# A change to a kernel

A Trainium2 kernel in Tile for eight cores. Each change is traced through the code before it is run; then its result is given, and at the end why.

## The inputs

From the reference program:

~~~python
D_MODEL = 1024
BATCH = 1
SEQ = 128
DEPTH = 1
DEC_BATCH = 1
DEC_SEQ = 1024
PAST_LEN = 128
GRID_W = 64
F_WIDTH = D_MODEL
F_GROUPS = 4
F_GROUP_W = F_WIDTH // F_GROUPS
D_INNER = 2 * D_MODEL
SSD_HEAD_DIM = 64
SSD_HEADS = D_INNER // SSD_HEAD_DIM
SSD_GROUPS = 8
D_STATE = 128
CONV_K = 3
CONV_DIM = D_INNER + 2 * SSD_GROUPS * D_STATE
CHUNK = 128
EPS = 1e-6
IN_WIDTH = 2 * F_WIDTH + D_INNER + CONV_DIM + 2 * SSD_HEADS + 2 * D_MODEL
kernel_name = "hybrid_fnet_ssd_prefix_diffusion_step"
_drawn_inputs = setup_float32
def setup_float32(seed: int = 0) -> dict:
    key = jax.random.key(0)
    ks = jax.random.split(key, 26)
    nrm = lambda k, shape, s: jax.random.normal(k, shape, jnp.float32) * s
    def dt_bias(k):
        u = jax.random.uniform(k, (DEPTH, SSD_HEADS), jnp.float32)
        dt0 = jnp.exp(u * (math.log(0.1) - math.log(0.001)) + math.log(0.001))
        return dt0 + jnp.log(-jnp.expm1(-dt0))
    st_shape = (DEC_BATCH, DEPTH, SSD_HEADS, SSD_HEAD_DIM, D_STATE)
    return {
        "x_prompt": nrm(ks[0], (BATCH, SEQ, D_MODEL), 1.0),
        "x_sample": nrm(ks[1], (DEC_BATCH, DEC_SEQ, D_MODEL), 1.0),
        "c": nrm(ks[2], (DEC_BATCH, D_MODEL), 1.0),
        "state_ssd_fwd": nrm(ks[3], st_shape, 0.05),
        "state_ssd_bwd": nrm(ks[4], st_shape, 0.05),
        "c_ctx": nrm(ks[5], (D_MODEL,), 1.0),
        "ada_w": nrm(ks[6], (DEPTH, D_MODEL, 3 * D_MODEL), 0.5 * D_MODEL ** -0.5),
        "ada_b": nrm(ks[7], (DEPTH, 3 * D_MODEL), 0.02),
        "pre_norm_w": 1.0 + nrm(ks[8], (DEPTH, D_MODEL), 0.1),
        "post_norm_w": 1.0 + nrm(ks[9], (DEPTH, D_MODEL), 0.1),
        "w_in": nrm(ks[10], (DEPTH, D_MODEL, IN_WIDTH), D_MODEL ** -0.5),
        "conv_w": nrm(ks[11], (DEPTH, CONV_K, CONV_DIM), CONV_K ** -0.5),
        "conv_b": nrm(ks[12], (DEPTH, CONV_DIM), 0.02),
        "dt_bias_fwd": dt_bias(ks[13]),
        "dt_bias_bwd": dt_bias(ks[14]),
        "a_log_fwd": jnp.log(jax.random.uniform(ks[15], (DEPTH, SSD_HEADS), jnp.float32, 1.0, 16.0)),
        "a_log_bwd": jnp.log(jax.random.uniform(ks[16], (DEPTH, SSD_HEADS), jnp.float32, 1.0, 16.0)),
        "d_skip": 1.0 + nrm(ks[17], (DEPTH, SSD_HEADS), 0.1),
        "ssd_norm_w": 1.0 + nrm(ks[18], (DEPTH, D_INNER), 0.1),
        "fnet_w": nrm(ks[19], (DEPTH, F_WIDTH, F_WIDTH), F_WIDTH ** -0.5),
        "w_branch_f": nrm(ks[20], (DEPTH, F_WIDTH, D_MODEL), F_WIDTH ** -0.5),
        "w_branch_s": nrm(ks[21], (DEPTH, D_INNER, D_MODEL), D_INNER ** -0.5),
        "w_out": nrm(ks[22], (DEPTH, D_MODEL, D_MODEL), D_MODEL ** -0.5),
    }
def setup_float32(seed=0):
    import zlib
    import numpy as np
    out = dict(_drawn_inputs(seed))
    spreads = {}
    factors = {}
    for name, (base, spread) in spreads.items():
        noise = np.random.default_rng([zlib.crc32(name.encode()), seed]).standard_normal(out[name].shape)
        drawn = base * np.exp(spread * noise) if base else spread * noise
        out[name] = __import__('jax').numpy.asarray(drawn.astype(out[name].dtype))
    for name, factor in factors.items():
        out[name] = (out[name] * factor).astype(out[name].dtype)
    return out
def setup_inputs():
    return {k: jnp.asarray(v).astype(jnp.bfloat16) for k, v in setup_float32(0).items()}
~~~

## The kernel

This version passes the check below.

~~~python
import numpy as np
import ml_dtypes
import concourse.bass as bass
from concourse import mybir
from concourse.libnrt import PhysicalAddress, get_dma_mask_from_physical, logical_to_physical_core_id
F32 = mybir.dt.float32
BF = mybir.dt.bfloat16
ACT = mybir.ActivationFunctionType
OP = mybir.AluOpType
GROUPS = [list(range(8))]
EPS = 1e-6
ENG = mybir.EngineType
def input_shard_spec():
    return {}
def _bf(a):
    return np.ascontiguousarray(a).astype(ml_dtypes.bfloat16)
def _tables():
    i = np.arange(128)
    ident = np.eye(128)
    le = (i[:, None] <= i[None, :]).astype(np.float64)
    ge = (i[:, None] >= i[None, :]).astype(np.float64)
    gt = (i[:, None] > i[None, :]).astype(np.float64)
    lt = (i[:, None] < i[None, :]).astype(np.float64)
    ones = np.ones((128, 128))
    lp = 2 * np.pi * ((i[:, None] * i[None, :]) % 128) / 128
    np_ = 1.0 / np.sqrt(128 * 256)
    consts = np.stack([ident, le, ge, gt, lt, ones, np.cos(lp) * np_, -np.sin(lp) * np_], axis=1)
    w = np.arange(256)
    cs = np.zeros((2, 256, 129))
    for h in range(2):
        k = 64 * h + np.arange(64)
        th = 2 * np.pi * ((w[:, None] * k[None, :]) % 256) / 256
        cs[h, :, 0:64] = np.cos(th)
        cs[h, :, 64] = np.cos(2 * np.pi * ((w * (128 + 64 * h)) % 256) / 256)
        cs[h, :, 65:129] = np.sin(th)
    cs8 = np.stack([cs[g % 2] for g in range(8)])
    t, u = np.arange(1024), np.arange(576)
    th = 2 * np.pi * ((4 * (t // 64)[:, None] * (u // 64)[None, :] + (t % 64)[:, None] * (u % 64)[None, :]) % 64) / 64
    n = 1.0 / 512
    tab = np.stack([np.cos(th) * n, -np.sin(th) * n])
    return _bf(consts), _bf(cs8), _bf(tab)
def kernel(tc, ins, outs):
    nc = tc.nc
    v, a, g, pe, sy = nc.vector, nc.scalar, nc.gpsimd, nc.tensor, nc.sync
    consts_np, cs_np, tab_np = _tables()
    consts_d = nc.inline_tensor(consts_np, name="k_consts")
    cs_d = nc.inline_tensor(cs_np, name="k_cs")
    tab_d = nc.inline_tensor(tab_np, name="k_tab")
    pid = sy.partition_id()
    win = ins["w_in"][0].rearrange("(k p) n -> p k n", p=128)
    ncd = nc.allow_non_contiguous_dma(reason="narrow weight columns")
    with ncd, tc.sbuf_pool(name="sb", bufs=1) as sb, tc.psum_pool(name="ps", bufs=1) as ps:
        def T(shape, name, tag=None, dtype=BF, bufs=1):
            return sb.tile(list(shape), dtype, name=name, tag=tag or name, bufs=bufs)
        def mmt(dtype=F32, shape=(128, 512)):
            return ps.tile(list(shape), dtype, name="mm", tag="mm", bufs=3)
        def tpt(shape):
            return ps.tile(list(shape), BF, name="tp", tag="tp", bufs=1)
        def load(t, src):
            sy.dma_start(out=t, in_=src)
        def gather0(bufs, pieces):
            with tc.collective(replica_groups=GROUPS, shared_outs=bufs, sems=len(pieces), alternate_barrier_sems=True) as cc:
                for arm in tc.SwitchCoreId([ENG.Pool], n=256):
                    rank = arm.logical % 8
                    base = arm.logical - rank
                    phys = [logical_to_physical_core_id(base + r, arm.node_id_4, trn_type="TRN2") for r in range(8)]
                    masks_ = [get_dma_mask_from_physical(p, phys[0]) for p in phys]
                    if rank:
                        pa = PhysicalAddress.from_phys(phys[0])
                        for i, (dst, src, _) in enumerate(pieces):
                            cc.remote_dma(dst(rank), src, remote_sem=cc.sems[i], pid=pa.pnc, routing_id=pa.rid, dma_engine_mask=masks_[rank])
                    else:
                        cc.wait_entry_barrier(synchronizes=bufs)
                        total = sum(bin(m_).count("1") for m_ in masks_[1:])
                        for i, (_, _, buf) in enumerate(pieces):
                            cc.wait_inc(cc.sems[i], total, acquire=[buf])
        cst = T([128, 8, 128], "cst")
        ident = cst[:, 0, :]
        masks = cst[:, 1:3, :]
        ones = cst[:, 5, :]
        hT = T([128, 8, 1152], "hT")
        ada_all = T([128, 8, 6], "ada_all", dtype=F32)
        s1 = T([128, 8, 2], "s1", dtype=F32)
        sh = T([128, 8, 2], "sh", dtype=F32)
        xT = T([128, 4, 1152], "xT")
        xdt = T([128, 9, 2, 256], "xdt")
        Bt = T([128, 9, 128], "Bt")
        sz = T([128, 9, 256], "sz")
        dt = T([128, 9, 8], "dt", dtype=F32)
        da = T([128, 9, 8], "da")
        ecs = T([128, 9, 8], "ecs", dtype=F32)
        cd = T([128, 9, 8], "cd", dtype=F32)
        nh = T([128, 16], "nh", dtype=F32)
        parf = T([128, 64], "parf", dtype=F32)
        v.memset(nh[:], -0.5)
        xall = T([128, 9, 1024], "xall", "A")
        xsrc = [ins["x_sample"][0, 128 * t:128 * t + 128, :] for t in range(8)] + [ins["x_prompt"][0]]
        crow = T([16, 128], "crow")
        load(cst[:, 0:1, :], consts_d[:, 0:1, :])
        load(crow[0:8, :], ins["c"][0].rearrange("(k p) -> k p", p=128))
        load(crow[8:16, :], ins["c_ctx"].rearrange("(k p) -> k p", p=128))
        for t in range(2):
            load(xall[:, t, :], xsrc[t])
        adw = T([128, 8, 384], "adw", "T6")
        load(adw[:], ins["ada_w"][0].rearrange("(k p) n -> p k n", p=128)[:, :, bass.ds(pid * 384, 384)])
        adr = T([3, 128], "adr")
        load(adr[:], ins["ada_b"][0, bass.ds(pid * 384, 384)].rearrange("(j p) -> j p", p=128))
        for t in range(2, 5):
            load(xall[:, t, :], xsrc[t])
        prow = T([34, 128], "prow")
        load(prow[0:8, :], ins["pre_norm_w"][0].rearrange("(k p) -> k p", p=128))
        load(prow[8:16, :], ins["post_norm_w"][0].rearrange("(k p) -> k p", p=128))
        ss = T([128, 9], "ss", dtype=F32)
        rs = T([128, 9], "rs", dtype=F32)
        ms = T([128, 9], "ms", dtype=F32)
        dg = T([128, 9, 128], "dg", "lA")
        def stat(t):
            jk = T([128, 1024], "jk", "T2", bufs=4)
            if t % 2 == 0:
                a.activation(jk[:], xall[:, t, :], ACT.Square, accum_out=ss[:, t:t + 1])
            else:
                v.tensor_tensor_reduce(out=jk[:], in0=xall[:, t, :], in1=xall[:, t, :], scale=1.0, scalar=0.0, op0=OP.mult, op1=OP.add, accum_out=ss[:, t:t + 1])
        def rstd(t0, t1_):
            sl_ = slice(t0, t1_)
            v.tensor_scalar(out=ms[:, sl_], in0=ss[:, sl_], scalar1=1.0 / 1024, scalar2=EPS, op0=OP.mult, op1=OP.add)
            g.tensor_tensor(out=rs[:, sl_], in0=ms[:, sl_], in1=nh[:, 0:t1_ - t0], op=OP.pow)
        def diag(t0, t1_):
            for t in range(t0, t1_):
                v.tensor_scalar(out=dg[:, t, :], in0=ident, scalar1=rs[:, t:t + 1], scalar2=None, op0=OP.mult)
        def xpose(k, t0, t1_, cnd):
            m = mmt()
            for t in range(t0, t1_):
                pe.matmul(m[:, 128 * (t - t0):128 * (t - t0) + 128], lhsT=xall[:, t, 128 * k:128 * k + 128], rhs=dg[:, t, :], start=True, stop=True)
            o = hT[:, k, 128 * t0:128 * t1_]
            i_ = m[:, 0:128 * (t1_ - t0)]
            if k % 2 == 0:
                a.activation(o, i_, ACT.Identity, scale=s1[:, k, cnd:cnd + 1], bias=sh[:, k, cnd:cnd + 1])
            else:
                v.tensor_scalar(out=o, in0=i_, scalar1=s1[:, k, cnd:cnd + 1], scalar2=sh[:, k, cnd:cnd + 1], op0=OP.mult, op1=OP.add)
        raws = {}
        segs = ((0, 512, 1), (512, 512, 513), (1024, 128, 1027))
        def xbc(blk, sg_):
            if sg_ == 0:
                raw = T([128, 1156], "raw", bufs=2)
                v.memset(raw[:, 0:1], 0.0)
                v.memset(raw[:, 1025:1027], 0.0)
                v.memset(raw[:, 1155:1156], 0.0)
                raws[blk] = raw
            lo, n, o = segs[sg_]
            m = mmt()
            for k in range(8):
                pe.matmul(m[:, 0:n], lhsT=wx[:, k, 128 * blk:128 * blk + 128], rhs=hT[:, k, lo:lo + n], start=k == 0, stop=k == 7)
            a.copy(raws[blk][:, o:o + n], m[:, 0:n])
        hrow = T([1, 20], "hrow")
        def late_params():
            tp = tpt((128, 34))
            pe.transpose(tp[:, 0:34], prow[0:34, :], ident[0:34, 0:34])
            v.tensor_copy(out=parf[:, 16:18], in_=tp[:, 16:18])
            v.tensor_scalar(out=parf[:, 18:34], in0=tp[:, 18:34], scalar1=0.5, scalar2=None, op0=OP.mult)
            m = ps.tile([128, 512], F32, name="sc", tag="y", bufs=2)
            pe.matmul(m[:, 0:20], lhsT=ones[0:1, :], rhs=hrow[:], start=True, stop=True)
            v.tensor_copy(out=parf[:, 34:54], in_=m[:, 0:20])
        with tc.manual_schedule(engines={ENG.DVE, ENG.Activation, ENG.PE}):
            th = T([128, 16], "th", dtype=F32)
            cps = tpt((128, 16))
            pe.transpose(cps[:], crow[:], ident[0:16, 0:16])
            a.activation(th[:], cps[:], ACT.Tanh, scale=0.5)
            sc_c = T([128, 2, 8], "sc_c")
            t1 = T([128, 16], "t1", dtype=F32)
            v.scalar_tensor_tensor(out=t1[:], in0=th[:], scalar=1.0, in1=cps[:], op0=OP.add, op1=OP.mult)
            v.tensor_scalar(out=sc_c[:].rearrange("p c k -> p (c k)"), in0=t1[:], scalar1=0.5, scalar2=None, op0=OP.mult)
            stat(0)
            stat(1)
            ap_ = mmt()
            for j in range(3):
                for k in range(8):
                    pe.matmul(ap_[:, 2 * j:2 * j + 2], lhsT=adw[:, k, 128 * j:128 * j + 128], rhs=sc_c[:, :, k], start=k == 0, stop=k == 7)
            tp = tpt((128, 4))
            pe.transpose(tp[:, 0:3], adr[:], ident[0:3, 0:3])
            adb = T([128, 3], "adb", dtype=F32)
            v.tensor_copy(out=adb[:], in_=tp[:, 0:3])
            ada = T([128, 3, 2], "ada", dtype=F32)
            v.tensor_tensor(out=ada[:], in0=ap_[:, 0:6].rearrange("p (j c) -> p j c", j=3), in1=adb[:].unsqueeze(2).broadcast_to([128, 3, 2]), op=OP.add)
            with tc.collective(replica_groups=GROUPS, shared_outs=[ada_all[:]], sems=1) as cc:
                inc = cc.remote_dma_broadcast_einops(ada_all[:], ada[:].rearrange("p j c -> p (j c)"), remote_sem=cc.sems[0], repeat="R p f -> S p R f")
                cc.wait_inc(cc.sems[0], inc, acquire=[ada_all[:]])
            v.tensor_copy(out=xall[:, 5:9, 0:1].rearrange("p t o -> p (t o)"), in_=ada[:].rearrange("p j c -> p (j c)")[:, 0:4])
            wx = T([128, 8, 512], "wx", "T8")
            wdt = T([128, 8, 8], "wdt")
            load(xall[:, 5, :], xsrc[5])
            load(xall[:, 6, :], xsrc[6])
            load(wx[:, :, 256:384], win[:, :, bass.ds(pid * 128 + 6144, 128)])
            load(xall[:, 7, :], xsrc[7])
            load(xall[:, 8, :], xsrc[8])
            load(wx[:, :, 0:256], win[:, :, bass.ds(pid * 256 + 4096, 256)])
            load(wdt[:, :, 0:4], win[:, :, bass.ds(pid * 4 + 8192, 4)])
            load(wdt[:, :, 4:8], win[:, :, bass.ds(pid * 4 + 8224, 4)])
            for o, n in ((0, "dt_bias_fwd"), (4, "dt_bias_bwd"), (8, "a_log_fwd"), (12, "a_log_bwd"), (16, "d_skip")):
                load(hrow[:, o:o + 4], ins[n][:, bass.ds(pid * 4, 4)])
            load(cst[:, 1:8, :], consts_d[:, 1:8, :])
            load(wx[:, :, 384:512], win[:, :, bass.ds(pid * 128 + 7168, 128)])
            load(prow[16:18, :], ins["ssd_norm_w"][0, bass.ds(pid * 256, 256)].rearrange("(b p) -> b p", p=128))
            cw, cb = ins["conv_w"][0], ins["conv_b"][0]
            for b in range(2):
                load(prow[18 + 3 * b:21 + 3 * b, :], cw[:, bass.ds(pid * 256 + 128 * b, 128)])
            load(prow[24:27, :], cw[:, bass.ds(pid * 128 + 2048, 128)])
            load(prow[27:30, :], cw[:, bass.ds(pid * 128 + 3072, 128)])
            load(prow[30:32, :], cb[bass.ds(pid * 256, 256)].rearrange("(b p) -> b p", p=128))
            load(prow[32:33, :], cb[bass.ds(pid * 128 + 2048, 128)].unsqueeze(0))
            load(prow[33:34, :], cb[bass.ds(pid * 128 + 3072, 128)].unsqueeze(0))
            rstd(0, 2)
            stat(2)
            stat(3)
            diag(0, 2)
            rstd(2, 4)
            tp = tpt((128, 16))
            pe.transpose(tp[:, 0:16], prow[0:16, :], ident[0:16, 0:16])
            v.tensor_copy(out=parf[:, 0:16], in_=tp[:, 0:16])
            adv = ada_all[:].rearrange("p r (j c) -> p (r j) c", c=2)
            v.tensor_copy(out=sh[:], in_=adv[:, 0:8, :])
            v.scalar_tensor_tensor(out=s1[:], in0=adv[:, 8:16, :], scalar=1.0, in1=parf[:, 0:8].unsqueeze(2).broadcast_to([128, 8, 2]), op0=OP.add, op1=OP.mult)
            diag(2, 4)
            stat(4)
            for k in range(8):
                xpose(k, 0, 4, 0)
                if k == 3:
                    stat(5)
                    stat(6)
                    rstd(4, 6)
                if k == 5:
                    diag(4, 6)
                    stat(7)
                    stat(8)
                    rstd(6, 9)
            diag(6, 9)
            xbc(2, 0)
            for k in range(8):
                xpose(k, 4, 8, 0)
            xbc(0, 0)
            for k in range(8):
                xpose(k, 8, 9, 1)
            xbc(2, 1)
            xbc(2, 2)
            late_params()
        wz = T([128, 8, 256], "wz", "T4")
        load(wz[:], win[:, :, bass.ds(pid * 256 + 2048, 256)])
        wu = T([128, 8, 256], "wu", "T4a")
        load(wu[:], win[:, :, bass.ds((pid // 2) * 256, 256)])
        cs = T([128, 2, 129], "cs")
        load(cs[:], cs_d[bass.ds(pid, 1), :, :].rearrange("o (b p) n -> p (o b) n", p=128))
        st_in = T([128, 2, 2, 128], "st_in", "st")
        for d, n in enumerate(("state_ssd_fwd", "state_ssd_bwd")):
            load(st_in[:, d], ins[n][0, 0].rearrange("h p n -> (h p) n")[bass.ds(pid * 256, 256), :].rearrange("(b p) n -> p b n", p=128))
        dp = ps.tile([128, 9, 8], F32, name="sc", tag="y", bufs=2)
        for t in range(9):
            for k in range(8):
                pe.matmul(dp[:, t, :], lhsT=hT[:, k, 128 * t:128 * t + 128], rhs=wdt[:, k, :], start=k == 0, stop=k == 7)
        dr = T([128, 9, 8], "dr", dtype=F32)
        v.tensor_tensor(out=dr[:], in0=dp[:], in1=parf[:, 34:42].unsqueeze(1).broadcast_to([128, 9, 8]), op=OP.add)
        nx = T([128, 9, 8], "nx", dtype=F32)
        v.scalar_tensor_tensor(out=nx[:], in0=dr[:], scalar=-1.0, in1=dr[:], op0=OP.mult, op1=OP.min)
        ex = T([128, 9, 8], "ex", dtype=F32)
        a.activation(ex[:], nx[:], ACT.Exp)
        ln = T([128, 9, 8], "ln", dtype=F32)
        a.activation(ln[:], ex[:], ACT.Ln, bias=1.0)
        v.scalar_tensor_tensor(out=dt[:], in0=dr[:], scalar=0.0, in1=ln[:], op0=OP.max, op1=OP.add)
        ea = T([128, 8], "ea", dtype=F32)
        a.activation(ea[:], parf[:, 42:50], ACT.Exp)
        v.scalar_tensor_tensor(out=da[:], in0=dt[:], scalar=-1.0, in1=ea[:].unsqueeze(1).broadcast_to([128, 9, 8]), op0=OP.mult, op1=OP.mult)
        cp = ps.tile([128, 5, 72], F32, name="sc", tag="y", bufs=2)
        daf = da[:].rearrange("p c h -> p (c h)")
        for j, lm in enumerate((1, 2, 5, 3, 4)):
            pe.matmul(cp[:, j, :], lhsT=cst[:, lm, :], rhs=daf, start=True, stop=True)
        cpv = cp[:].rearrange("p j (c h) -> p j c h", h=8)
        edc = T([128, 9, 8], "edc", dtype=F32)
        a.activation(ecs[:, :, 0:4], cpv[:, 0, :, 0:4], ACT.Exp)
        a.activation(ecs[:, :, 4:8], cpv[:, 1, :, 4:8], ACT.Exp)
        a.activation(cd[:], cpv[:, 2], ACT.Exp)
        a.activation(edc[:, :, 0:4], cpv[:, 3, :, 0:4], ACT.Exp)
        a.activation(edc[:, :, 4:8], cpv[:, 4, :, 4:8], ACT.Exp)
        E = T([128, 9, 4, 128], "E")
        for i, c in enumerate((8, 0, 7, 1, 6, 2, 5, 3, 4)):
            rh = T([128, 2, 4, 128], "rh", "T2", bufs=4)
            (v if i % 3 == 0 else g).tensor_tensor(
                out=rh[:], in0=masks.unsqueeze(2).broadcast_to([128, 2, 4, 128]),
                in1=da[:, c, :].rearrange("p (d r) -> p d r", d=2).unsqueeze(3).broadcast_to([128, 2, 4, 128]), op=OP.mult)
            sg = ps.tile([128, 512], F32, name="sg", tag="sg", bufs=1)
            pe.matmul(sg[:], lhsT=cst[:, 3, :], rhs=rh[:, 0].rearrange("p r l -> p (r l)"), start=True, stop=False)
            pe.matmul(sg[:], lhsT=cst[:, 4, :], rhs=rh[:, 1].rearrange("p r l -> p (r l)"), start=False, stop=True)
            a.activation(E[:, c].rearrange("p r l -> p (r l)"), sg[:], ACT.Exp)
        wcols = ((18, 19, 20), (21, 22, 23), (24, 25, 26), (27, 28, 29))
        for blk, sg_ in ((2, -1), (0, 1), (0, 2), (1, 0), (1, 1), (1, 2), (3, 0), (3, 1), (3, 2)):
            if sg_ >= 0:
                xbc(blk, sg_)
            raw = raws[blk]
            if sg_ in (0, 1):
                continue
            w0, w1, w2 = wcols[blk]
            c1 = T([128, 1154], "c1")
            v.tensor_scalar(out=c1[:], in0=raw[:, 0:1154], scalar1=parf[:, w0:w0 + 1], scalar2=parf[:, 30 + blk:31 + blk], op0=OP.mult, op1=OP.add)
            c2 = T([128, 1154], "c2")
            v.scalar_tensor_tensor(out=c2[:], in0=raw[:, 1:1155], scalar=parf[:, w1:w1 + 1], in1=c1[:], op0=OP.mult, op1=OP.add)
            c3 = T([128, 1154], "c3")
            v.scalar_tensor_tensor(out=c3[:], in0=raw[:, 2:1156], scalar=parf[:, w2:w2 + 1], in1=c2[:], op0=OP.mult, op1=OP.add)
            ct = T([128, 1154], "ct", "c1")
            a.activation(ct[:], c3[:], ACT.Tanh)
            for p0, q0, n in ((0, 0, 1024), (1026, 1024, 128)):
                v.scalar_tensor_tensor(out=xT[:, blk, q0:q0 + n], in0=ct[:, p0:p0 + n], scalar=1.0, in1=c3[:, p0:p0 + n], op0=OP.add, op1=OP.mult)
        wuT = T([128, 2, 1024], "wuT", "T4b")
        for b in range(2):
            tp = tpt((128, 8, 128))
            for k in range(8):
                pe.transpose(tp[:, k, :], wu[:, k, 128 * b:128 * b + 128], ident)
            a.copy(wuT[:, b, :], tp[:].rearrange("p k n -> p (k n)"))
        WF = T([128, 8, 129], "WF")
        for k0, n in ((0, 3), (3, 3), (6, 2)):
            m = mmt()
            for k in range(k0, k0 + n):
                o = 129 * (k - k0)
                for b in range(2):
                    pe.matmul(m[:, o:o + 129], lhsT=wuT[:, b, 128 * k:128 * k + 128], rhs=cs[:, b, :], start=b == 0, stop=b == 1)
            v.tensor_copy(out=WF[:, k0:k0 + n, :], in_=m[:, 0:129 * n].rearrange("p (k n) -> p k n", k=n))
        for t2 in (4, 0, 1, 2, 3):
            nt = 2 if t2 < 4 else 1
            m = mmt()
            for tt in range(nt):
                t = 2 * t2 + tt
                for k in range(8):
                    pe.matmul(m[:, 256 * tt:256 * tt + 256], lhsT=hT[:, k, 128 * t:128 * t + 128], rhs=wz[:, k, :], start=k == 0, stop=k == 7)
            a.activation(sz[:, 2 * t2:2 * t2 + nt, :].rearrange("p t n -> p (t n)"), m[:, 0:256 * nt], ACT.Silu)
        s0 = T([128, 2, 256], "s0")
        tp = tpt((128, 4, 128))
        for d in range(2):
            for b in range(2):
                pe.transpose(tp[:, 2 * d + b, :], st_in[:, d, b, :], ident)
        a.copy(s0[:].rearrange("p d n -> p (d n)"), tp[:].rearrange("p b n -> p (b n)"))
        CS = T([128, 2, 8, 256], "CS", "T8")
        dD = T([128, 2, 128], "dD")
        for b in range(2):
            v.tensor_tensor(out=dD[:, b, :].rearrange("p (r q) -> p r q", r=2), in0=ident.rearrange("p (r q) -> p r q", r=2),
                            in1=parf[:, 50 + 2 * b:52 + 2 * b].unsqueeze(2).broadcast_to([128, 2, 64]), op=OP.mult)
        stt = T([128, 4, 128], "stt", "st")
        def heads(ap):
            return ap.rearrange("p d (r q) -> p d r q", r=4)
        def bc64(ap):
            return ap.rearrange("p (d r) -> p d r", d=2).unsqueeze(3).broadcast_to([128, 2, 4, 64])
        for i, c in enumerate((8, 0, 7, 1, 6, 2, 5, 3, 4)):
            tp = tpt((128, 3, 128)) if i % 2 else ps.tile([128, 3, 128], BF, name="sg", tag="sg", bufs=1)
            for b in range(3):
                pe.transpose(tp[:, b, :], xT[:, b, 128 * c:128 * c + 128], ident)
            xv = tp[:, 0:2, :].rearrange("p b (r q) -> p (b r) q", r=2)
            v.tensor_tensor(out=heads(xdt[:, c]), in0=xv.unsqueeze(1).broadcast_to([128, 2, 4, 64]), in1=bc64(dt[:, c, :]), op=OP.mult)
            a.copy(Bt[:, c, :], tp[:, 2, :])
            xw = T([128, 2, 256], "xw", bufs=2)
            g.tensor_tensor(out=heads(xw[:]), in0=heads(xdt[:, c]), in1=bc64(edc[:, c, :]), op=OP.mult)
            st = ps.tile([128, 512], F32, name="yo", tag="yo", bufs=1)
            if c < 8:
                pe.matmul(st[:], lhsT=Bt[:, c, :], rhs=xw[:].rearrange("p d n -> p (d n)"), start=True, stop=True)
                a.copy(CS[:, 0, c, :], st[:, 0:256])
                a.copy(CS[:, 1, 7 - c, :], st[:, 256:512])
            else:
                for d in range(2):
                    for b in range(2):
                        pe.matmul(st[:, 256 * d + 128 * b:256 * d + 128 * b + 128], lhsT=xw[:, d, 128 * b:128 * b + 128], rhs=Bt[:, c, :], start=True, stop=True)
                a.copy(stt[:].rearrange("p b n -> p (b n)"), st[:])
        sd = nc.dram_tensor("s_gather", [8, 128, 512], BF)
        gather0([sd[:, :, :]], [(lambda r: sd[r], stt[:].rearrange("p b n -> p (b n)"), sd[:, :, :])])
        with tc.If(pid == 0):
            for d in range(2):
                for b in range(2):
                    so = outs[2 + d][0, 0].rearrange("(R b r) p n -> b R (r p) n", R=8, b=2)[b]
                    sy.dma_start(out=so[0], in_=stt[:, 2 * d + b, :])
                    sy.dma_start(out=so[1:8], in_=sd[1:8, :, 128 * (2 * d + b):128 * (2 * d + b) + 128])
        cdx = T([128, 2, 8, 4], "cdx", dtype=F32)
        v.tensor_copy(out=cdx[:, 0], in_=cd[:, 0:8, 0:4])
        v.tensor_copy(out=cdx[:, 1], in_=cd[:, 7::-1, 4:8])
        for j in range(7):
            prev = s0[:] if j == 0 else CS[:, :, j - 1, :]
            tm = T([128, 2, 256], "tm", bufs=1)
            v.tensor_tensor(out=heads(tm[:]), in0=heads(prev), in1=cdx[:, :, j, :].unsqueeze(3).broadcast_to([128, 2, 4, 64]), op=OP.mult)
            v.tensor_tensor(out=CS[:, :, j, :], in0=tm[:], in1=CS[:, :, j, :], op=OP.add)
        tab = T([128, 2, 8, 576], "tab", "A")
        for j in range(2):
            load(tab[:, j], tab_d[j].rearrange("(k p) n -> p k n", p=128))
        wg = T([128, 8, 384], "wg")
        for j, o in enumerate((1024, 8256, 9280)):
            load(wg[:, :, 128 * j:128 * j + 128], win[:, :, bass.ds(pid * 128 + o, 128)])
        fw = T([128, 8, 1024], "fw", "W", bufs=3)
        fsrc = ins["fnet_w"][0].rearrange("(q k) n -> k q n", k=256)
        fdst = fw[:].rearrange("p (q h) n -> p q h n", h=2)
        for h in range(2):
            load(fdst[0:64, :, h, :], fsrc[64 * h:64 * h + 64])
            load(fdst[64:65, :, h, :], fsrc[128 + 64 * h:129 + 64 * h])
            load(fdst[65:128, :, h, :], fsrc[193 - 64 * h:256 - 64 * h])
        def big(name, src, tag="W", bufs=3):
            w = T([128, 8, 1024], name, tag, bufs=bufs)
            load(w[:], src.rearrange("(k p) n -> p k n", p=128))
            return w
        wbf = big("wbf", ins["w_branch_f"][0])
        wbs0 = big("wbs0", ins["w_branch_s"][0, 0:1024, :])
        lA = T([128, 9, 128], "lA")
        lB = T([128, 9, 128], "lB")
        for t0 in (0, 3, 6):
            m = mmt()
            for t in range(t0, t0 + 3):
                o = 129 * (t - t0)
                for k in range(8):
                    pe.matmul(m[:, o:o + 129], lhsT=hT[:, k, 128 * t:128 * t + 128], rhs=WF[:, k, :], start=k == 0, stop=k == 7)
            mv = m[:, 0:387].rearrange("p (t n) -> p t n", t=3)
            ts_ = slice(t0, t0 + 3)
            a.copy(lA[:, ts_, 0:65], mv[:, :, 0:65])
            a.copy(lA[:, ts_, 65:128], mv[:, :, 63:0:-1])
            a.copy(lB[:, ts_, 0:64], mv[:, :, 65:129])
            a.activation(lB[:, ts_, 64:65], mv[:, :, 65:66], ACT.Copy, scale=-1.0)
            a.activation(lB[:, ts_, 65:128], mv[:, :, 128:65:-1], ACT.Copy, scale=-1.0)
        f_s = T([128, 8, 144], "f_s", "c1")
        f_r = T([128, 8, 144], "f_r", "c2")
        m = mmt()
        pe.matmul(m[:, 0:128], lhsT=lA[:, 8, :], rhs=cst[:, 6, :], start=True, stop=False)
        pe.matmul(m[:, 0:128], lhsT=lB[:, 8, :], rhs=cst[:, 7, :], start=False, stop=True)
        for t in range(8):
            pe.matmul(m[:, 128:192], lhsT=lA[:, t, :], rhs=tab[:, 0, t, 512:576], start=t == 0, stop=False)
            pe.matmul(m[:, 128:192], lhsT=lB[:, t, :], rhs=tab[:, 1, t, 512:576], start=False, stop=t == 7)
        a.copy(f_s[:, :, 128:144], m[:, 0:128].rearrange("p (s t) -> p s t", s=8))
        a.copy(f_s[:, 4, 64:128], m[:, 128:192])
        mq, mp = mmt(), mmt()
        for t in range(8):
            pe.matmul(mq[:], lhsT=lB[:, t, :], rhs=tab[:, 1, t, 0:512], start=t == 0, stop=t == 7)
        for t in range(8):
            pe.matmul(mp[:], lhsT=lA[:, t, :], rhs=tab[:, 0, t, 0:512], start=t == 0, stop=t == 7)
        q = T([128, 8, 64], "q", "T2", dtype=F32, bufs=4)
        a.copy(q[:].rearrange("p r c -> p (r c)"), mq[:])
        mpr = mp[:].rearrange("p (r c) -> p r c", c=64)
        v.tensor_tensor(out=f_s[:, 0:4, 0:128].rearrange("p s (h c) -> p h s c", h=2), in0=mpr.rearrange("p (h s) c -> p h s c", h=2), in1=q[:].rearrange("p (h s) c -> p h s c", h=2), op=OP.add)
        for so, co_, hi, lo_ in ((slice(4, 8), 0, 4, 0), (slice(5, 8), 64, 7, 4)):
            for co, ci in ((slice(1, 64), slice(63, 0, -1)), (slice(0, 1), slice(0, 1))):
                o = f_s[:, so, co_ + co.start:co_ + co.stop]
                v.tensor_tensor(out=o, in0=mpr[:, hi:lo_:-1, ci], in1=q[:, hi:lo_:-1, ci], op=OP.subtract)
        with tc.collective(replica_groups=GROUPS, shared_outs=[f_r[:]], sems=1) as cc:
            inc = cc.remote_dma_broadcast_einops(f_r[:], f_s[:], remote_sem=cc.sems[0], rearrange="R p S c -> S p R c")
            cc.wait_inc(cc.sems[0], inc, acquire=[f_r[:]])
        wbs1 = big("wbs1", ins["w_branch_s"][0, 1024:2048, :], "A", 1)
        g_s = T([128, 8, 3, 144], "g_s", "T6")
        g_r = T([128, 8, 3, 144], "g_r")
        def gate_unit(j):
            for lo, n in ((0, 512), (512, 512), (1024, 128)):
                m = mmt()
                for k in range(8):
                    pe.matmul(m[:, 0:n], lhsT=wg[:, k, 128 * j:128 * j + 128], rhs=hT[:, k, lo:lo + n], start=k == 0, stop=k == 7)
                if lo < 1024:
                    s_ = 4 * (lo // 512)
                    dst = g_s[:, s_:s_ + 4, j, 0:128].rearrange("p s (h c) -> p h s c", h=2)
                    mv = m[:].rearrange("p (h s c) -> p h s c", h=2, s=4)
                    mv = mv[:, ::-1] if lo else mv
                else:
                    dst = g_s[:, :, j, 128:144]
                    mv = m[:, 0:n].rearrange("p (s t) -> p s t", s=8)
                a.activation(dst, mv, ACT.Silu if j == 0 else ACT.Tanh, scale=1.0 if j == 0 else 0.5)
        def gate_exchange():
            with tc.collective(replica_groups=GROUPS, shared_outs=[g_r[:]], sems=1) as cc:
                inc = cc.remote_dma_broadcast_einops(g_r[:].rearrange("p r j c -> p r (j c)"), g_s[:].rearrange("p r j c -> p r (j c)"), remote_sem=cc.sems[0], rearrange="R p S c -> S p R c")
                cc.wait_inc(cc.sems[0], inc, acquire=[g_r[:]])
        NB = ((0, 3), (3, 3), (6, 2))
        def proj(ws, rhs, evac):
            nk = len(rhs)
            for n0, cnt in NB:
                m = mmt()
                for i in range(cnt):
                    n = n0 + i
                    for k in range(nk):
                        pe.matmul(m[:, 144 * i:144 * i + 144], lhsT=ws(k)[:, 128 * n:128 * n + 128], rhs=rhs[k], start=k == 0, stop=k == nk - 1)
                evac(n0, cnt, m[:, 0:144 * cnt].rearrange("p (n t) -> p n t", n=cnt))
        f1 = T([128, 8, 144], "f1", "c3")
        mf = T([128, 8, 144], "mf", "c1")
        wref = {}
        def fnet_unit():
            proj(lambda k: fw[:, k], [f_r[:, k, :] for k in range(8)],
                 lambda n0, cnt, m: v.tensor_tensor(out=f1[:, n0:n0 + cnt, :], in0=m, in1=g_r[:, n0:n0 + cnt, 0, :], op=OP.mult))
            wref["wo"] = big("wo", ins["w_out"][0])
        def branch_unit():
            proj(lambda k: wbf[:, k], [f1[:, k, :] for k in range(8)],
                 lambda n0, cnt, m: v.scalar_tensor_tensor(out=mf[:, n0:n0 + cnt, :], in0=g_r[:, n0:n0 + cnt, 1, :], scalar=1.0, in1=m, op0=OP.add, op1=OP.mult))
        for j in range(3):
            gate_unit(j)
        gate_exchange()
        gpT = T([128, 8, 2], "gpT")
        v.tensor_tensor(out=gpT[:], in0=adv[:, 16:24, :], in1=parf[:, 8:16].unsqueeze(2).broadcast_to([128, 8, 2]), op=OP.mult)
        gp = T([128, 2, 512], "gp", "T4b")
        for c_ in range(2):
            m = mmt()
            for k in range(4):
                for hf in range(2):
                    pe.matmul(m[64 * hf:64 * hf + 64, 128 * k:128 * k + 128], lhsT=gpT[:, 4 * hf + k, c_:c_ + 1].broadcast_to([128, 64]), rhs=ident, start=True, stop=True)
            a.copy(gp[:, c_, :], m[:])
        fold = T([128, 128], "fold", dtype=F32)
        for h in range(2):
            v.tensor_tensor(out=fold[:, 64 * h:64 * h + 64], in0=ident[:, 0:64], in1=ident[:, 64:128], op=OP.add)
        xown = T([128, 3, 512], "xown", "T6")
        v.memset(xown[:, 2, :], 0.0)
        for hf in range(2):
            cl = slice(512 * hf, 512 * hf + 512)
            load(xown[64 * hf:64 * hf + 64, 0, :], ins["x_sample"][0, bass.ds(pid * 64 + 256, 64), cl])
            load(xown[64 * hf:64 * hf + 16, 2, :], ins["x_prompt"][0, bass.ds(pid * 16, 16), cl])
            load(xown[64 * hf:64 * hf + 64, 1, :], ins["x_sample"][0, bass.ds(pid * 64 + (pid // 4) * 512, 64), cl])
        mt = [T([128, 8, 128], "mtA", "lA"), T([128, 8, 64], "mtB", "lB")]
        v.memset(mt[0][:, :, 80:128], 0.0)
        def branch_s(i):
            N, o, step = ((80, 64, 4), (64, 0, 8))[i]
            for n0 in range(0, 8, step):
                m = mmt()
                for n in range(n0, n0 + step):
                    for k in range(16):
                        pe.matmul(m[:, N * (n - n0):N * (n - n0) + N], lhsT=(wbs0 if k < 8 else wbs1)[:, k % 8, 128 * n:128 * n + 128],
                                  rhs=y_r[i][:, k // 2, k % 2, :], start=k == 0, stop=k == 15)
                t_ = T([128, step, N], "mst", "T1", bufs=2)
                v.scalar_tensor_tensor(out=t_[:], in0=g_r[:, n0:n0 + step, 2, o:o + N], scalar=1.0, in1=m[:, 0:N * step].rearrange("p (n t) -> p n t", n=step), op0=OP.add, op1=OP.mult)
                v.tensor_tensor(out=mt[i][:, n0:n0 + step, 0:N], in0=t_[:], in1=mf[:, n0:n0 + step, o:o + N], op=OP.add)
        y_s = [T([128, 8, 2, 80], "y_sA", "wg"), T([128, 8, 2, 64], "y_sB", "T4a")]
        y_r = [T([128, 8, 2, 80], "y_rA"), T([128, 8, 2, 64], "y_rB", "T4")]
        def y_exchange(i):
            with tc.collective(replica_groups=GROUPS, shared_outs=[y_r[i][:]], sems=1) as cc:
                inc = cc.remote_dma_broadcast_einops(y_r[i][:].rearrange("p r j c -> p r (j c)"), y_s[i][:].rearrange("p r j c -> p r (j c)"), remote_sem=cc.sems[0], rearrange="R p S c -> S p R c")
                cc.wait_inc(cc.sems[0], inc, acquire=[y_r[i][:]])
        yss = T([128, 9], "yss", dtype=F32)
        yms = T([128, 9], "yms", dtype=F32)
        yrs = T([128, 9], "yrs", dtype=F32)
        units = {8: fnet_unit, 2: branch_unit, 5: lambda: y_exchange(0), 6: lambda: branch_s(0), 7: lambda: y_exchange(1)}
        for c in (8, 3, 4, 2, 5, 1, 6, 0, 7):
            cs_ = slice(128 * c, 128 * c + 128)
            yb = ps.tile([128, 384], F32, name="y", tag="y", bufs=2)
            yp, scp = yb[:, 0:256], yb[:, 256:384]
            pe.matmul(scp, lhsT=xT[:, 2, cs_], rhs=xT[:, 3, cs_], start=True, stop=True)
            SF = T([128, 2, 128], "SF", bufs=2)
            v.tensor_tensor(out=SF[:], in0=scp.unsqueeze(1).broadcast_to([128, 2, 128]), in1=masks, op=OP.mult)
            G = T([128, 2, 4, 128], "G", "raw", bufs=2)
            v.tensor_tensor(out=G[:], in0=SF[:].unsqueeze(2).broadcast_to([128, 2, 4, 128]), in1=E[:, c].unsqueeze(1).broadcast_to([128, 2, 4, 128]), op=OP.mult)
            for b in range(2):
                pe.matmul(yp[:, 128 * b:128 * b + 128], lhsT=xT[:, b, cs_], rhs=dD[:, b, :], start=b == 0, stop=False)
            for d in range(2):
                for r in range(4):
                    pe.matmul(yp[:, 64 * r:64 * r + 64], lhsT=G[:, d, r, :], rhs=xdt[:, c, d, 64 * r:64 * r + 64], start=False, stop=(c == 8 and d == 1 and r == 3))
            if c < 8:
                yo = ps.tile([128, 512], F32, name="yo", tag="yo" if c % 2 else "sg", bufs=1)
                pe.matmul(yo[:, 0:256], lhsT=xT[:, 3, cs_], rhs=s0[:, 0, :] if c == 0 else CS[:, 0, c - 1, :], start=True, stop=True)
                pe.matmul(yo[:, 256:512], lhsT=xT[:, 3, cs_], rhs=s0[:, 1, :] if c == 7 else CS[:, 1, 6 - c, :], start=True, stop=True)
                ty = T([128, 2, 256], "ty", bufs=2)
                v.tensor_tensor(out=ty[:].rearrange("p d (r q) -> p (d r) q", r=4), in0=yo[:].rearrange("p (h q) -> p h q", h=8),
                                in1=ecs[:, c, :].unsqueeze(2).broadcast_to([128, 8, 64]), op=OP.mult)
                pe.matmul(yp, lhsT=ident, rhs=ty[:, 0, :], start=False, stop=False)
                pe.matmul(yp, lhsT=ident, rhs=ty[:, 1, :], start=False, stop=True)
            yz = T([128, 256], "yz", bufs=2)
            v.tensor_tensor(out=yz[:], in0=yp, in1=sz[:, c, :], op=OP.mult)
            yj = T([128, 256], "yj", bufs=1)
            a.activation(yj[:], yz[:], ACT.Square, accum_out=yss[:, c:c + 1])
            v.tensor_scalar(out=yms[:, c:c + 1], in0=yss[:, c:c + 1], scalar1=1.0 / 256, scalar2=EPS, op0=OP.mult, op1=OP.add)
            g.tensor_tensor(out=yrs[:, c:c + 1], in0=yms[:, c:c + 1], in1=nh[:, 0:1], op=OP.pow)
            yn = T([128, 256], "yn", bufs=2)
            v.tensor_scalar(out=yn[:], in0=yz[:], scalar1=yrs[:, c:c + 1], scalar2=None, op0=OP.mult)
            tp = tpt((128, 2, 128))
            for b in range(2):
                pe.transpose(tp[:, b, :], yn[:, 128 * b:128 * b + 128], ident)
            for b in range(2):
                ysc = parf[:, 16 + b:17 + b]
                if c == 8:
                    a.activation(y_s[0][:, :, b, 64:80], tp[:, b, :].rearrange("p (s t) -> p s t", s=8), ACT.Copy, scale=ysc)
                else:
                    i_, s_ = (0, 2 * c - 4) if 2 <= c < 6 else (1, 2 * c if c < 2 else 2 * c - 8)
                    a.activation(y_s[i_][:, s_:s_ + 2, b, 0:64], tp[:, b, :].rearrange("p (s t) -> p s t", s=2), ACT.Copy, scale=ysc)
            if c in units:
                units[c]()
        oss = T([128, 3, 3], "oss", dtype=F32)
        wo = wref["wo"]
        def out_tokens(i, lhs):
            m = mmt()
            for k in range(8):
                for hf in range(2):
                    pe.matmul(m[64 * hf:64 * hf + 64, :], lhsT=lhs(k), rhs=wo[:, k, 512 * hf:512 * hf + 512], start=k == 0, stop=k == 7)
            oj = T([128, 512], "oj", "ty", bufs=2)
            a.activation(oj[:], m[:], ACT.Square, accum_out=oss[:, i, 0:1])
            tot = ps.tile([128, 1], F32, name="tot", tag="sg", bufs=1)
            pe.matmul(tot[:], lhsT=fold[:], rhs=oss[:, i, 0:1], start=True, stop=True)
            v.tensor_scalar(out=oss[:, i, 1:2], in0=tot[:], scalar1=1.0 / 1024, scalar2=4 * EPS, op0=OP.mult, op1=OP.add)
            g.tensor_tensor(out=oss[:, i, 2:3], in0=oss[:, i, 1:2], in1=nh[:, 0:1], op=OP.pow)
            t_ = T([128, 512], "ot", "T1", bufs=2)
            v.scalar_tensor_tensor(out=t_[:], in0=m[:], scalar=oss[:, i, 2:3], in1=gp[:, 1 if i == 2 else 0, :], op0=OP.mult, op1=OP.mult)
            res = T([128, 512], "osb%d" % i, "T2", bufs=4)
            v.tensor_tensor(out=res[:], in0=t_[:], in1=xown[:, i, :], op=OP.add)
            return res
        osA = out_tokens(0, lambda k: mt[0][:, k, 0:64])
        osP = out_tokens(2, lambda k: mt[0][:, k, 64:128])
        pb = T([128, 1024], "pb", "T2", bufs=4)
        ob = [T([128, 8, 512], "obA", "hT"), T([128, 8, 512], "obB", "W", bufs=3)]
        gather0([ob[0][:], pb[:]],
                [(lambda r: ob[0][:, r, :], osA[:], ob[0][:])] +
                [((lambda r, hf=hf: pb[16 * r:16 * r + 16, 512 * hf:512 * hf + 512]), osP[64 * hf:64 * hf + 16, :], pb[:]) for hf in range(2)])
        with tc.If(pid == 0):
            for hf in range(2):
                cl = slice(512 * hf, 512 * hf + 512)
                rl = slice(64 * hf, 64 * hf + 64)
                sy.dma_start(out=outs[1][0, 256:320, cl], in_=osA[rl, :])
                sy.dma_start(out=outs[1][0, 320:768, cl].rearrange("(g t) n -> t g n", t=64), in_=ob[0][rl, 1:8, :])
                sy.dma_start(out=outs[0][0, 0:16, cl], in_=osP[64 * hf:64 * hf + 16, :])
            sy.dma_start(out=outs[0][0, 16:128, :], in_=pb[16:128, :])
        branch_s(1)
        osB = out_tokens(1, lambda k: mt[1][:, k, :])
        gather0([ob[1][:]], [(lambda r: ob[1][:, r, :], osB[:], ob[1][:])])
        with tc.If(pid == 0):
            for hf in range(2):
                cl = slice(512 * hf, 512 * hf + 512)
                rl = slice(64 * hf, 64 * hf + 64)
                sy.dma_start(out=outs[1][0, 0:64, cl], in_=osB[rl, :])
                sy.dma_start(out=outs[1][0, 64:256, cl].rearrange("(g t) n -> t g n", t=64), in_=ob[1][rl, 1:4, :])
                sy.dma_start(out=outs[1][0, 768:1024, cl].rearrange("(g t) n -> t g n", t=64), in_=ob[1][rl, 4:8, :])
~~~

## The check

Each version is built for the chip and then run in the instruction-level simulator with its race detector on. The run must end, and the outputs must be finite and agree with the reference within bounds. A version can fail by a data race, a semaphore race, a deadlock, NaN or inf, wrong values, a read of memory that it has not written, or a refusal by the build. The simulator fills memory that was never written with NaN and refuses most reads of bytes that still belong to an earlier tile. Tile gives a tile its slot at its first write; tiles of one tag take their slots in the order in which the code first writes them, while other ready work may be reordered; a deadlock over slots is found when the kernel is built.

## Change 1, to the kernel above

~~~diff
--- before.py
+++ after.py
@@ -257,13 +257,7 @@
                 pe.matmul(dp[:, t, :], lhsT=hT[:, k, 128 * t:128 * t + 128], rhs=wdt[:, k, :], start=k == 0, stop=k == 7)
         dr = T([128, 9, 8], "dr", dtype=F32)
         v.tensor_tensor(out=dr[:], in0=dp[:], in1=parf[:, 34:42].unsqueeze(1).broadcast_to([128, 9, 8]), op=OP.add)
-        nx = T([128, 9, 8], "nx", dtype=F32)
-        v.scalar_tensor_tensor(out=nx[:], in0=dr[:], scalar=-1.0, in1=dr[:], op0=OP.mult, op1=OP.min)
-        ex = T([128, 9, 8], "ex", dtype=F32)
-        a.activation(ex[:], nx[:], ACT.Exp)
-        ln = T([128, 9, 8], "ln", dtype=F32)
-        a.activation(ln[:], ex[:], ACT.Ln, bias=1.0)
-        v.scalar_tensor_tensor(out=dt[:], in0=dr[:], scalar=0.0, in1=ln[:], op0=OP.max, op1=OP.add)
+        a.activation(dt[:], dr[:], ACT.Softplus)
         ea = T([128, 8], "ea", dtype=F32)
         a.activation(ea[:], parf[:, 42:50], ACT.Exp)
         v.scalar_tensor_tensor(out=da[:], in0=dt[:], scalar=-1.0, in1=ea[:].unsqueeze(1).broadcast_to([128, 9, 8]), op0=OP.mult, op1=OP.mult)
@@ -279,15 +273,17 @@
         a.activation(edc[:, :, 0:4], cpv[:, 3, :, 0:4], ACT.Exp)
         a.activation(edc[:, :, 4:8], cpv[:, 4, :, 4:8], ACT.Exp)
         E = T([128, 9, 4, 128], "E")
+        masks4 = T([128, 2, 128, 4], "masks4", "T1x")
+        g.tensor_copy(out=masks4[:], in_=masks.unsqueeze(3).broadcast_to([128, 2, 128, 4]))
         for i, c in enumerate((8, 0, 7, 1, 6, 2, 5, 3, 4)):
-            rh = T([128, 2, 4, 128], "rh", "T2", bufs=4)
-            (v if i % 3 == 0 else g).tensor_tensor(
-                out=rh[:], in0=masks.unsqueeze(2).broadcast_to([128, 2, 4, 128]),
-                in1=da[:, c, :].rearrange("p (d r) -> p d r", d=2).unsqueeze(3).broadcast_to([128, 2, 4, 128]), op=OP.mult)
-            sg = ps.tile([128, 512], F32, name="sg", tag="sg", bufs=1)
-            pe.matmul(sg[:], lhsT=cst[:, 3, :], rhs=rh[:, 0].rearrange("p r l -> p (r l)"), start=True, stop=False)
-            pe.matmul(sg[:], lhsT=cst[:, 4, :], rhs=rh[:, 1].rearrange("p r l -> p (r l)"), start=False, stop=True)
-            a.activation(E[:, c].rearrange("p r l -> p (r l)"), sg[:], ACT.Exp)
+            rh = T([128, 2, 128, 4], "rh", "T2", bufs=4)
+            (v if i % 2 == 0 else g).tensor_tensor(
+                out=rh[:], in0=masks4[:],
+                in1=da[:, c, :].rearrange("p (d r) -> p d r", d=2).unsqueeze(2).broadcast_to([128, 2, 128, 4]), op=OP.mult)
+            sg = ps.tile([128, 512], F32, name="sg", tag=("sg", "yo")[i % 2], bufs=1)
+            pe.matmul(sg[:], lhsT=cst[:, 3, :], rhs=rh[:, 0].rearrange("p l r -> p (l r)"), start=True, stop=False)
+            pe.matmul(sg[:], lhsT=cst[:, 4, :], rhs=rh[:, 1].rearrange("p l r -> p (l r)"), start=False, stop=True)
+            a.activation(E[:, c].rearrange("p r l -> p l r"), sg[:].rearrange("p (l r) -> p l r", r=4), ACT.Exp)
         wcols = ((18, 19, 20), (21, 22, 23), (24, 25, 26), (27, 28, 29))
         for blk, sg_ in ((2, -1), (0, 1), (0, 2), (1, 0), (1, 1), (1, 2), (3, 0), (3, 1), (3, 2)):
             if sg_ >= 0:
@@ -327,7 +323,7 @@
                 t = 2 * t2 + tt
                 for k in range(8):
                     pe.matmul(m[:, 256 * tt:256 * tt + 256], lhsT=hT[:, k, 128 * t:128 * t + 128], rhs=wz[:, k, :], start=k == 0, stop=k == 7)
-            a.activation(sz[:, 2 * t2:2 * t2 + nt, :].rearrange("p t n -> p (t n)"), m[:, 0:256 * nt], ACT.Silu)
+            a.copy(sz[:, 2 * t2:2 * t2 + nt, :].rearrange("p t n -> p (t n)"), m[:, 0:256 * nt])
         s0 = T([128, 2, 256], "s0")
         tp = tpt((128, 4, 128))
         for d in range(2):
@@ -363,6 +359,8 @@
                     for b in range(2):
                         pe.matmul(st[:, 256 * d + 128 * b:256 * d + 128 * b + 128], lhsT=xw[:, d, 128 * b:128 * b + 128], rhs=Bt[:, c, :], start=True, stop=True)
                 a.copy(stt[:].rearrange("p b n -> p (b n)"), st[:])
+        szf = sz[:].rearrange("p t n -> p (t n)")
+        a.activation(szf, szf, ACT.Silu)
         sd = nc.dram_tensor("s_gather", [8, 128, 512], BF)
         gather0([sd[:, :, :]], [(lambda r: sd[r], stt[:].rearrange("p b n -> p (b n)"), sd[:, :, :])])
         with tc.If(pid == 0):
@@ -480,9 +478,6 @@
         def branch_unit():
             proj(lambda k: wbf[:, k], [f1[:, k, :] for k in range(8)],
                  lambda n0, cnt, m: v.scalar_tensor_tensor(out=mf[:, n0:n0 + cnt, :], in0=g_r[:, n0:n0 + cnt, 1, :], scalar=1.0, in1=m, op0=OP.add, op1=OP.mult))
-        for j in range(3):
-            gate_unit(j)
-        gate_exchange()
         gpT = T([128, 8, 2], "gpT")
         v.tensor_tensor(out=gpT[:], in0=adv[:, 16:24, :], in1=parf[:, 8:16].unsqueeze(2).broadcast_to([128, 8, 2]), op=OP.mult)
         gp = T([128, 2, 512], "gp", "T4b")
@@ -524,7 +519,8 @@
         yss = T([128, 9], "yss", dtype=F32)
         yms = T([128, 9], "yms", dtype=F32)
         yrs = T([128, 9], "yrs", dtype=F32)
-        units = {8: fnet_unit, 2: branch_unit, 5: lambda: y_exchange(0), 6: lambda: branch_s(0), 7: lambda: y_exchange(1)}
+        units = {8: [lambda: gate_unit(0)], 3: [lambda: gate_unit(1)], 4: [lambda: gate_unit(2), gate_exchange], 5: [lambda: y_exchange(0)],
+                 1: [fnet_unit], 6: [branch_unit], 0: [lambda: branch_s(0)], 7: [lambda: y_exchange(1)]}
         for c in (8, 3, 4, 2, 5, 1, 6, 0, 7):
             cs_ = slice(128 * c, 128 * c + 128)
             yb = ps.tile([128, 384], F32, name="y", tag="y", bufs=2)
@@ -567,7 +563,8 @@
                     i_, s_ = (0, 2 * c - 4) if 2 <= c < 6 else (1, 2 * c if c < 2 else 2 * c - 8)
                     a.activation(y_s[i_][:, s_:s_ + 2, b, 0:64], tp[:, b, :].rearrange("p (s t) -> p s t", s=2), ACT.Copy, scale=ysc)
             if c in units:
-                units[c]()
+                for u_ in units[c]:
+                    u_()
         oss = T([128, 3, 3], "oss", dtype=F32)
         wo = wref["wo"]
         def out_tokens(i, lhs):
~~~

### Trace

1. The hunks, in order:
   - Hunk 1 drops `nx`, `ex` and `ln` (288 B each per partition). It writes `dt` with one `ACT.Softplus` of `dr`.
   - Hunk 2 adds `masks4` [128,2,128,4] bf16 under the new tag `T1x`, reorders `rh` to (l r), alternates the engine by `i % 2`, alternates `sg` between PSUM tags `sg` and `yo`, and stores E through a permuted view.
   - Hunk 3 evacuates z to `sz` with a plain copy.
   - Hunk 4 applies Silu in place on all of `sz` after the state loop.
   - Hunk 5 removes the early calls `gate_unit(0..2)` and `gate_exchange()`.
   - Hunks 6 and 7 turn `units` into lists and call the gate units at c = 8, 3, 4. `fnet_unit` moves to c = 1, `branch_unit` to c = 6 and `branch_s(0)` to c = 0. Tags touched include `T6` (`g_s`, `xown`), `wg` (`wg`, `y_sA`), `mm`, `W`, `c1`, `c3`.

2. Softplus. The old lines form max(dr,0) + ln(1 + exp(-|dr|)), which is softplus, so the meaning is kept. Is the function available? The Trainium skill's list under ScalarE gives names followed by an ellipsis and does not mention Softplus. Nothing printed decides it; it stays a small open risk of refusal.

3. Space. Does `masks4` fit? Growth is 2·128·4·2 = 2048 B, less 864 B, so +1184 B. The total is near the limit and is added up in bytes:
   - `W` 49152, `hT` 18432, `A` 18432: 86016.
   - `xT`, `xdt`, `E` at 9216 each: 113664. `T8` 8192 and `T2` 8192: 130048.
   - `T6` 6912, `g_r` 6912, `wg` 6144: 150016. `T4`, `T4a`, `T4b` at 4096 each: 162304.
   - `sz` 4608, `raw` 4624, `c1`–`c3` 6924: 178460.
   - `Bt`, `lA`, `lB` 6912, `y_rA` 2560, `WF` 2064: 189996.
   - `cst`, `xw`, `ty`, `T1` at 2048 each: 198188.
   - `s0`, `st`, `tm`, `SF`, `yz`, `yn` at 1024 each: 204332. `dD`, `fold`, `yj`: 205868.
   - The small tiles, without `nx`, `ex`, `ln`: 4444, giving 210312.
   - With `masks4`: 212360.

   The limit is about 208 KiB. Rounding odd sizes to 32 B adds about 440 B, giving 212800. It fits, narrowly.

4. Mask product. `masks` is `cst[:, 1:3, :]`, loaded by the `cst[:, 1:8, :]` load, so `masks4` reads written bytes. `rh[p,d,l,r]` = mask[p,d,l]·da[p,d,r]. The matmul column is 4l + r. `sg[:].rearrange("p (l r) -> p l r", r=4)` pairs with `E[:, c].rearrange("p r l -> p l r")`, so E[r,l] receives the right element. Each operand has at most three free dims. GpSimd touches only SBUF here. Values agree.

5. PSUM. Banks are mm 3, tp 1, sg 1, yo 1, y 2 = 8. For i = 0 the tile takes `sg`, for i = 1 `yo`, for i = 8 `sg`. Each is released by its own Exp. The next `yo` users, the `st` tiles, are written later in the code. Closed by one reader per tile.

6. Silu. `sz` is written by five copies covering t = 0..8, then rewritten through `szf` with identical input and output addresses, elementwise, 2304 elements. The first consumer, `in1=sz[:, c, :]`, is later in the code and Tile orders it after that write. One extra bf16 rounding of z is small. Closed.

7. Unit order against data. The trips run 8, 3, 4, 2, 5, 1, 6, 0, 7.
   - `g_r` arrives after c = 4. `fnet_unit` at c = 1 reads `g_r[..0..]`, `branch_unit` at 6 reads row 1, `branch_s(0)` at 0 reads row 2.
   - `y_exchange(0)` at c = 5 follows 8, 3, 4, 2, 5, which fill `y_sA`. `y_exchange(1)` at 7 follows 1, 6, 0, 7.
   - `wref["wo"]` is set at c = 1 and read after the loop. `wo` reuses `fw`'s slot after its last read.

   Data order is sound. Slots remain.

8. Tag `wg`, bufs 1. The first `y_sA` write is at c = 8: `a.activation(y_s[0][:, :, b, 64:80], ...)`. It stands before the `for u_ in units[c]` calls. `wg` is still to be read by `gate_unit(0)` at 8, `gate_unit(1)` at 3 and `gate_unit(2)` at 4. Is this a cycle by itself? `y_sA` must wait until all three gate units have read `wg`, though they are later in the code. Their operands (`wg`, `hT`) do not depend on `y_sA`, so reordering could in principle let them run first, if their own results can be stored. That depends on `g_s`, taken next.

9. Tag `T6`, bufs 1 by default. Its tiles are `adw`, `g_s` and `xown`. The `T(...)` call for `g_s` comes first, but a slot is given at the first write.
   - Before the change, `gate_unit(0)` wrote `g_s` ahead of `v.memset(xown[:, 2, :], 0.0)`. `gate_exchange` was the last reader of `g_s`, so `xown` could follow.
   - After the change, the early calls are gone. The first write among the two is now that memset, followed by the loads of `xown`. The first write of `g_s` is in `gate_unit(0)` at c = 8, inside the later loop.

   The slot order becomes `adw`, `xown`, `g_s`.

10. When is `xown` released? Its readers are `in1=xown[:, i, :]` in `out_tokens(0)`, `out_tokens(2)` and `out_tokens(1)`, all after the loop. `out_tokens(0)` needs `mt[0]` from `branch_s(0)`, which reads `g_r[:, n0:n0 + step, 2, ...]` and `mf`. `g_r` is filled by `gate_exchange`, which sends `g_s`. So `g_s` waits for the release of `xown`, which waits for `out_tokens`, `branch_s`, `g_r` and then `g_s`. This cycle closes in every order, since tiles of one tag are first written in code order.

11. Could other work break it? Reordering cannot place the `g_s` write ahead of the memset, and there is no second `T6` slot. The gate accumulators in `mm` are read only by activations into `g_s`, so they also stay live. With the gates blocked, `y_sA` of step 8 is blocked too. Nothing leaves the cycle.

12. Ranking. The `T6` cycle is certain, and the slot allocator meets it while building. The `wg` inversion adds a second obstacle. The unlisted Softplus and the narrow space margin are possible refusals only. The forecast is a deadlock over slots, found at build, with `g_s` waiting on `xown`.

Verdict before the run: it deadlocks (chance of passing: 3 in 100).

### Result

The version deadlocked.

~~~text
concourse.bass_interp.DeadlockException: Deadlock detected!
Tile wo_1877 (needed by I-1878, InstDMACopy from kernel.py::60) is waiting for a slot of tag 'W' of pool 'sb' (bufs=3); all of that tag's slots are held by fw_1295, wbf_1302, wbs0_1304.
Tile y_sA_1493 (needed by I-1527, InstActivation from kernel.py::561) is waiting for a slot of tag 'wg' of pool 'sb' (bufs=1); all of that tag's slots are held by wg_1291.
Tile g_s_1452 (needed by I-1538, InstActivation from kernel.py::456) is waiting for a slot of tag 'T6' of pool 'sb' (bufs=1); all of that tag's slots are held by xown_1482.
Tile mm_1595 (needed by I-1596, InstMatmult from kernel.py::447) is waiting for a slot of tag 'mm' (without tag= or offset=, a tile's tag is its name) of pool 'ps' (bufs=3); all of that tag's slots are held by mm_1529, mm_1539, mm_1549.
Tile tp_1590 (needed by I-1591, InstMatmult from kernel.py::557) is waiting for a slot of tag 'tp' (without tag= or offset=, a tile's tag is its name) of pool 'ps' (bufs=1); all of that tag's slots are held by tp_1524.
Tile yn_1724 (needed by I-1725, InstTensorScalarPtr from kernel.py::554) is waiting for a slot of tag 'yn' (without tag= or offset=, a tile's tag is its name) of pool 'sb' (bufs=2); all of that tag's slots are held by yn_1588, yn_1654.
Tile y_1985 (needed by I-1986, InstMatmult from kernel.py::528) is waiting for a slot of tag 'y' (without tag= or offset=, a tile's tag is its name) of pool 'ps' (bufs=2); all of that tag's slots are held by y_1771, y_1879.
Tile yz_1794 (needed by I-1795, InstTensorTensor from kernel.py::548) is waiting for a slot of tag 'yz' (without tag= or offset=, a tile's tag is its name) of pool 'sb' (bufs=2); all of that tag's slots are held by yz_1718, yz_1754.
If the tiles on a line above must be live at the same time, raise bufs= for their tag or give some of them another tag.
[cut]
~~~

## Trying a fix

Steps 9 and 10 found it: `g_s_1452` waits for tag `T6`, held by `xown_1482`. Step 8's inversion is the `y_sA_1493` line, tag `wg` held by `wg_1291`. The repair writes `xown` after `gate_exchange` and must take `y_sA` off `wg`; `wo`, `mm` and `tp` are followers.

~~~diff
--- before.py
+++ after.py
@@ -492,10 +492,11 @@
             v.tensor_tensor(out=fold[:, 64 * h:64 * h + 64], in0=ident[:, 0:64], in1=ident[:, 64:128], op=OP.add)
         xown = T([128, 3, 512], "xown", "T6")
-        v.memset(xown[:, 2, :], 0.0)
-        for hf in range(2):
-            cl = slice(512 * hf, 512 * hf + 512)
-            load(xown[64 * hf:64 * hf + 64, 0, :], ins["x_sample"][0, bass.ds(pid * 64 + 256, 64), cl])
-            load(xown[64 * hf:64 * hf + 16, 2, :], ins["x_prompt"][0, bass.ds(pid * 16, 16), cl])
-            load(xown[64 * hf:64 * hf + 64, 1, :], ins["x_sample"][0, bass.ds(pid * 64 + (pid // 4) * 512, 64), cl])
+        def load_xown():
+            v.memset(xown[:, 2, :], 0.0)
+            for hf in range(2):
+                cl = slice(512 * hf, 512 * hf + 512)
+                load(xown[64 * hf:64 * hf + 64, 0, :], ins["x_sample"][0, bass.ds(pid * 64 + 256, 64), cl])
+                load(xown[64 * hf:64 * hf + 16, 2, :], ins["x_prompt"][0, bass.ds(pid * 16, 16), cl])
+                load(xown[64 * hf:64 * hf + 64, 1, :], ins["x_sample"][0, bass.ds(pid * 64 + (pid // 4) * 512, 64), cl])
         mt = [T([128, 8, 128], "mtA", "lA"), T([128, 8, 64], "mtB", "lB")]
         v.memset(mt[0][:, :, 80:128], 0.0)
@@ -511,5 +512,5 @@
                 v.scalar_tensor_tensor(out=t_[:], in0=g_r[:, n0:n0 + step, 2, o:o + N], scalar=1.0, in1=m[:, 0:N * step].rearrange("p (n t) -> p n t", n=step), op0=OP.add, op1=OP.mult)
                 v.tensor_tensor(out=mt[i][:, n0:n0 + step, 0:N], in0=t_[:], in1=mf[:, n0:n0 + step, o:o + N], op=OP.add)
-        y_s = [T([128, 8, 2, 80], "y_sA", "wg"), T([128, 8, 2, 64], "y_sB", "T4a")]
+        y_s = [T([128, 8, 2, 80], "y_sA", "T4a"), T([128, 8, 2, 64], "y_sB", "wg")]
         y_r = [T([128, 8, 2, 80], "y_rA"), T([128, 8, 2, 64], "y_rB", "T4")]
         def y_exchange(i):
@@ -520,5 +521,5 @@
         yms = T([128, 9], "yms", dtype=F32)
         yrs = T([128, 9], "yrs", dtype=F32)
-        units = {8: [lambda: gate_unit(0)], 3: [lambda: gate_unit(1)], 4: [lambda: gate_unit(2), gate_exchange], 5: [lambda: y_exchange(0)],
+        units = {8: [lambda: gate_unit(0)], 3: [lambda: gate_unit(1)], 4: [lambda: gate_unit(2), gate_exchange, load_xown], 5: [lambda: y_exchange(0)],
                  1: [fnet_unit], 6: [branch_unit], 0: [lambda: branch_s(0)], 7: [lambda: y_exchange(1)]}
         for c in (8, 3, 4, 2, 5, 1, 6, 0, 7):
~~~

The order on `T6` becomes `adw`, `g_s`, `xown`. `y_sA` (2560 B) takes `T4a` after `wu` (4096 B) is dead, and `y_sB` (2048 B), first written at c = 1, takes `wg` after the gate units. No tag grows, so the total stays at 212800 B, by this count, of about 208 KiB. What remains is what the deadlock may have hidden: that narrow margin, and whether `ACT.Softplus` is accepted by the build and the simulator. Chance of passing: 66 in 100.

The patched version passed the check.

The pass confirms the `T6` cure and the fit in space, though not the exact 212800 B; the patched version was not run on a chip. The patch cures the fault and keeps the change. It gives up loading `xown` before the loop; any later unit before `out_tokens` would also serve. The text before the patch says that the repair "must" take `y_sA` off `wg`; no run tested that alone, and step 8 leaves `wg` a possible way out.

## Why change 1 failed

The rule that decides the case is the check's own: a tile takes its slot at its first write, and tiles of one tag do so in code order. With one slot, an earlier tile whose last reader depends on a later tile of that tag can never be released.

Before the change, the calls `gate_unit(j)` and `gate_exchange()` stood ahead of the first writes of both `xown` and `y_s[0]`, so each slot had served its earlier use by then.

On a chip. The build stops while the instructions are being ordered, so no program exists and nothing reaches a chip.

The trace in hindsight. The forecast was right, and by the right cause; steps 9 and 10 decided it. Step 8 named the `wg` inversion, which the message shows as a second wait. Whether it would deadlock without the first cycle stays open, because the patch mended both at once.

The patched version keeps `ACT.Softplus` and the sizes of all tags, and it passes. That settles the doubts of steps 2 and 3: the build and the simulator accept the function, and the tiles fit. The exact byte total, which rests on assumed rounding, is not shown by a pass.

To carry over. When producer calls move later past the first write of another tile of a single-slot tag, list that tag's first writes in the new code order and check that each earlier holder's last reader does not depend on the later tile.
